# A change to a kernel

A Trainium2 kernel in Tile. Each change is traced through the code before it is run; then its result is given, and at the end why.

## The inputs

From the reference program:

~~~python
D_MODEL = 1024
BATCH = 1
SEQ = 128
DEPTH = 1
DEC_BATCH = 1
DEC_SEQ = 1024
PAST_LEN = 128
GRID_W = 64
MIX_WIDTH = D_MODEL
LRU_WIDTH = MIX_WIDTH // 2
LRU_BLOCKS = 8
LRU_BLOCK_W = LRU_WIDTH // LRU_BLOCKS
LRU_CONV_WIDTH = 4
LRU_CONV_PAD_LEFT = 2
LRU_C = 8.0
RET_WIDTH = MIX_WIDTH - LRU_WIDTH
RET_HEADS = 4
RET_HEAD_DIM = RET_WIDTH // RET_HEADS
RET_CHUNK = 128
IN_WIDTH = 2 * LRU_WIDTH + 4 * RET_WIDTH
FFN_HIDDEN = ((8 * D_MODEL // 3 + 127) // 128) * 128
FFN_CONV_WIDTH = 3
N_MOD = 6
EPS = 1e-6
kernel_name = 'hymba_rglru_retention_convffn_dit_step'
~~~

The reference program's inputs, by name, type and shape:

~~~text
x_prompt: float32 [1, 128, 1024]
x_sample: float32 [1, 1024, 1024]
state_lru_fw: float32 [1, 1, 512]
state_lru_bw: float32 [1, 1, 512]
state_ret_fw: float32 [1, 1, 4, 128, 128]
state_ret_bw: float32 [1, 1, 4, 128, 128]
c: float32 [1, 1024]
c_ctx: float32 [1024]
norm1_w: float32 [1, 1024]
w_mod: float32 [1, 1024, 6144]
b_mod: float32 [1, 6144]
w_in: float32 [1, 1024, 3072]
lru_conv_w: float32 [1, 4, 512]
lru_conv_b: float32 [1, 512]
lru_wa_fw: float32 [1, 8, 64, 64]
lru_ba_fw: float32 [1, 512]
lru_wx_fw: float32 [1, 8, 64, 64]
lru_bx_fw: float32 [1, 512]
lru_lambda_fw: float32 [1, 512]
lru_wa_bw: float32 [1, 8, 64, 64]
lru_ba_bw: float32 [1, 512]
lru_wx_bw: float32 [1, 8, 64, 64]
lru_bx_bw: float32 [1, 512]
lru_lambda_bw: float32 [1, 512]
ret_decay_fw: float32 [1, 4]
ret_decay_bw: float32 [1, 4]
ret_gn_w: float32 [1, 512]
w_out: float32 [1, 1024, 1024]
norm2_w: float32 [1, 1024]
ffn_w_gate: float32 [1, 1024, 2816]
ffn_w_up: float32 [1, 1024, 2816]
ffn_conv_w: float32 [1, 3, 3, 2816]
ffn_conv_b: float32 [1, 2816]
ffn_w_down: float32 [1, 2816, 1024]
final_norm_w: float32 [1024]
~~~

## The kernel

This version passes the check below. Parts that the changes do not touch are left out, as marked.

~~~python
import numpy as np
import concourse.bass as bass
import concourse.tile as tile
from concourse import mybir
F32 = mybir.dt.float32
F32R = mybir.dt.float32r
BF16 = mybir.dt.bfloat16
AF = mybir.ActivationFunctionType
ALU = mybir.AluOpType
MUL, ADD, SUB = ALU.mult, ALU.add, ALU.subtract
D = 1024
T = 1152
NB = 3
BW = 384
NT = 9
KD = 8
LW = 512
FH = 2816
NF = 22
EPS = 1e-6
U = T
# ... lines 22 to 33 stand in the diff
        self.v, self.i = views, -1
    def __call__(self):
        self.i += 1
        return self.v[self.i % len(self.v)]
def body(tc, I, O):
    nc = tc.nc
    V, S, G, PE, Q = nc.vector, nc.scalar, nc.gpsimd, nc.tensor, nc.sync
    from contextlib import ExitStack
    ctx = ExitStack()
    with ctx:
# ... lines 44 to 47 left out
        dp = ctx.enter_context(tc.tile_pool(name="dp", bufs=1, space=bass.MemoryType.DRAM))
        ps = pp.tile([128, 8, 512], F32, name="ps")
        ysc = dp.tile([NT, KD, 128, 128], F32, name="ysc")
        x2sc = dp.tile([NT, 128, D], F32, name="x2sc")
        rvec = dp.tile([2, 4, 128], F32, name="rvec")
        tvec = dp.tile([4, 256], F32, name="tvec")
        mrow = dp.tile([2, 2, D], F32, name="mrow")
        def new(n):
            uid[0] += 1
            return cp_.tile([128, n], F32, name="c%d" % uid[0])
        uid = [0]
        ident, par = new(128), new(NP)
        silu_c, Ac1, Bc1, Ac2, Bc2 = (new(16) for _ in range(5))
# ... lines 61 to 67 stand in the diff
            return wp.tile([128, 1024], F32R, name="wh", tag="wh", bufs=3)
        def wl():
            return wp.tile([128, 1024], F32R, name="wl", tag="wl", bufs=3)
        def wg():
            return wp.tile([128, 1024], F32, name="wg", tag="g", bufs=2)
        def wt():
            return wp.tile([128, 1024], F32, name="wt", tag="wt", bufs=2)
        def ht_(n=U, dt=F32R, name="h"):
            return hp.tile([128, n], dt, name=name, tag="h")
        pj = tc.tile_pool(name="pj", bufs=1)
        pq = pj.__enter__()
        def u_(name, n=U, dt=F32):
            return pq.tile([128, n], dt, name=name, tag="u", bufs=NU)
        def t_(name, n, bufs):
# ... lines 82 to 89 stand in the diff
            return ps[:, b0:b0 + NB, 0:BW]
        gb = Rot([0, 3])
        sbk = Rot([6, 7])
        def mm(out, l, r, start, stop):
            PE.matmul(out, l, r, start=start, stop=stop, skip_group_check=True)
        after = None
        def prep(src, n=1024, new=None):
            with tc.high_priority(offset=PREP):
                raw, h, l = (a()[:, :n] for a in new or (wr, wh, wl))
                with tc.issue_after(after) if after else ExitStack():
                    Q.dma_start(raw, src)
# ... lines 101 to 141 stand in the diff
        def x_norm(t):
            ss, rs = stat[:, t:t + 1], stat[:, 16 + t:17 + t]
            if t < DSQ:
                S.activation(mj(), xt[t], AF.Square, accum_out=ss)
            else:
                V.scalar_tensor_tensor(mj(), xt[t], 1.0, xt[t], MUL, MUL, accum_out=ss)
            V.tensor_scalar(ss, ss, 1.0 / D, EPS, MUL, ADD)
            G.tensor_tensor(rs, ss, mh[:, 0:1], ALU.pow)
            if t < XS:
                V.tensor_scalar(xt[t], xt[t], rs, None, MUL)
            else:
# ... lines 153 to 161 stand in the diff
            na, y, s, s2, p = (sm[:, 16 * i:16 * i + 16] for i in range(1, 6))
            V.tensor_scalar(na, lamdec, -1.0, None, MUL)
            V.tensor_tensor(na, na, lamdec, ALU.min)
            G.tensor_tensor(y, ecol[:, 0:16], na, ALU.pow)
            V.tensor_scalar(s, y, 2.0, None, ADD)
# ... lines 167 to 170 left out
            for n in (13, 11, 9, 7, 5, 3):
                V.scalar_tensor_tensor(p, p, 1.0 / n, s2, ADD, MUL)
            V.scalar_tensor_tensor(p, p, 1.0, s, ADD, MUL)
            V.tensor_scalar(na, lamdec, -1.0, 0.0, MUL, ALU.max)
            V.scalar_tensor_tensor(p, p, 2.0, na, MUL, ADD)
            V.tensor_scalar(negsp, p[:, 0:8], -8.0, None, MUL)
            V.tensor_scalar(halfsp, p[:, 0:8], 4.0, None, MUL)
            return p
# ... lines 179 to 277 stand in the diff
        V.tensor_copy(vec[:, 8:12], rcol[:, 0:4])
        V.tensor_copy(vec[:, 12:16], rcol[:, 16:20])
        b = sbk()
        PE.transpose(ps[0:16, b, 0:128], vec, ident)
        vrow = t_("so", 128, 1)
        V.tensor_copy(vrow[0:16, :], ps[0:16, b, 0:128])
        for i in range(2):
            Q.dma_start(tvec[:, i * 128:(i + 1) * 128], vrow[4 * i:4 * i + 4, :])
            Q.dma_start(rvec[i], vrow[8 + 4 * i:12 + 4 * i, :])
        def mtile(i, kind, c):
            if i in early:
                return early[i]
# ... lines 290 to 300 stand in the diff
                v = gcol[:, 8 * c:8 * c + 8]
                V.tensor_tensor(v, v, pc(P_BG + 8 * g, 8), ADD)
            b = sbk()
            PE.transpose(ps[0:16, b, 0:128], gcol, ident)
            S.activation(grow[0:16, 0:128], ps[0:16, b, 0:128], AF.Copy)
            Q.dma_start(mrow[g].rearrange("c (k n) -> (c k) n", n=128), grow[0:16, 0:128])
        todo = [(m, k) for m in (1, 2, 3) for k in range(KD)]
        def mod_step():
            if not todo:
                return
            m, k = todo.pop(0)
            with tc.high_priority(offset=PREP):
                mod_bg(m, k, (Bc2, Ac2, gcol)[m - 1], crow, mj(), wg(), True)
            if m == 1:
# ... lines 315 to 322 stand in the diff
            cw = [pc(P_CW + 4 * j + c) for j in range(4)]
            for j in (0, 1, 3):
                for lo, hi in ((0, 128), (128, T)):
                    s, e = (lo + 2 - j, hi) if j < 2 else (lo, hi - 1)
                    V.scalar_tensor_tensor(xc[:, s:e], lx[:, s + j - 2:e + j - 2], cw[j], xc[:, s:e], MUL, ADD)
            xh, xl = u_("xh", dt=F32R), u_("xl", dt=F32R)
            S.activation(xh, xc, AF.Copy)
            V.tensor_tensor(xl, xc, xh.bitcast(F32), SUB)
            yield
            gw = [a.rearrange("p (g m) -> p g m", m=128) for a in wgt]
            def gate(i, dst):
                g = gb()
                gemm_T(g, (gw[0][:, i, :], gw[1][:, i, :]), [xh], [xl])
                S.activation(b3(dst), psg(g), AF.Sigmoid, bias=pc(P_GB + 4 * i + c))
            bufs = []
            for d in range(2):
                bufs.append((u_("P"), u_("Q")))
# ... lines 340 to 342 left out
            for d in range(2):
                P, Qq = bufs[d]
                Tt = u_("T")
                ns, hs = negsp[:, 4 * d + c:4 * d + c + 1], halfsp[:, 4 * d + c:4 * d + c + 1]
                h0 = pc(P_H0 + 4 * d + c)
                S.activation(Tt, P, AF.Tanh, scale=hs)
                S.activation(P, P, AF.Exp, scale=ns)
                V.tensor_tensor(Qq, Qq, xc, MUL)
                V.scalar_tensor_tensor(Tt, P, 1.0, Tt, ADD, MUL)
                V.scalar_tensor_tensor(P, Tt, 2.0, Tt, SUB, MUL)
                S.activation(P, P, AF.Sqrt, scale=-1.0)
                V.tensor_scalar(Tt, Tt, -1.0, 1.0, MUL, ADD)
                V.tensor_tensor(Qq, Qq, P, MUL)
                if d == 0:
                    V.tensor_tensor_scan(P[:, 0:128], Tt[:, 0:128], Qq[:, 0:128], 0.0, MUL, ADD)
                    V.tensor_tensor_scan(P[:, 128:], Tt[:, 128:], Qq[:, 128:], h0, MUL, ADD)
                    V.tensor_copy(nlru[:, c:c + 1], P[:, 0:1])
                else:
                    V.tensor_tensor_scan(P[:, 0:128][:, ::-1], Tt[:, 0:128][:, ::-1], Qq[:, 0:128][:, ::-1],
                                         0.0, MUL, ADD)
                    V.tensor_tensor_scan(P[:, 128:][:, ::-1], Tt[:, 128:][:, ::-1], Qq[:, 128:][:, ::-1],
                                         h0, MUL, ADD)
                    V.tensor_copy(nlru[:, 4 + c:5 + c], P[:, 127:128])
            Pf, Pb = bufs[0][0], bufs[1][0]
            V.tensor_tensor(Pf, Pf, Pb, ADD)
            yield
            gl, = mtile(4 + c, "l", c)
            V.tensor_tensor(Pf, Pf, gl, MUL)
            Q.dma_start(ysc[:, 2 * c].rearrange("t p i -> p t i"), Pf.rearrange("p (t i) -> p t i", i=128))
            yield
        def ret(h):
            RK, = mtile(12 + h, "k", h)
# ... lines 375 to 381 stand in the diff
            for i in range(2):
                Q.dma_start(msk[:, 128 * (i + 1):128 * (i + 2)], rvec[i, h:h + 1].to_broadcast([128, 128]))
            mT, hf, hb = (msk[:, i * 128:(i + 1) * 128] for i in range(3))
# ... lines 385 to 418 stand in the diff
            RG, = mtile(20 + h, "g", h)
            yield
            for blk in range(3):
                b = sbk()
                for i in range(3):
                    t = 3 * blk + i
                    mm(ps[:, b, i * 128:(i + 1) * 128], tl(RK, t), tl(RQ, t), True, True)
                am, qf, qb = t_("am", BW, 1), t_("qf", BW, 1), t_("qb", BW, 1)
                r3 = lambda v: v.rearrange("p (c n) -> p c n", n=128)
                V.tensor_tensor(r3(am), r3(ps[:, b, 0:BW]), bc(mT[:, ::-1]), MUL)
                qs = RQ[:, blk * BW:(blk + 1) * BW]
# ... lines 430 to 436 stand in the diff
                    o = ps[:, bo, i * 128:(i + 1) * 128]
# ... lines 438 to 458 stand in the diff
                for i in range(3):
                    st = bnst[:, 6 * i:6 * i + 6]
                    V.bn_stats(st, ps[:, bo, i * 128:(i + 1) * 128])
                    V.bn_aggr(bnag[:, 2 * i:2 * i + 2], st)
                var, rstd = gsc[:, 0:3], gsc[:, 3:6]
                V.tensor_scalar(var, ag[:, :, 1], EPS, None, ADD)
                G.tensor_tensor(rstd, var, mh[:, 0:3], ALU.pow)
                for i in range(3):
                    V.tensor_scalar(tl(on, i), ps[:, bo, i * 128:(i + 1) * 128], bnag[:, 2 * i:2 * i + 1],
                                    rstd[:, i:i + 1], SUB, MUL)
                b = sbk()
                for i in range(3):
                    PE.transpose(ps[:, b, i * 128:(i + 1) * 128], tl(on, i), ident)
                sl = slice(blk * BW, (blk + 1) * BW)
                V.scalar_tensor_tensor(RG[:, sl], ps[:, b, 0:BW], pc(P_GN + h), RG[:, sl], MUL, MUL)
# ... lines 474 to 490 stand in the diff
        h2 = [fp.tile([128, KD, U], F32R, name="h2%d" % i) for i in range(2)]
        h2h, h2l = ([v[:, k, :] for k in range(KD)] for v in h2)
        woh = [ht_(D, name="woh") for _ in range(KD)]
        wol = [ht_(D, name="wol") for _ in range(KD)]
        Y = {}
        def y_load(t, part):
            if part == 0:
                Y[t] = (wh(), wl())
            y, (h, l) = wr(), Y[t]
            sl = slice(0, 768) if part == 0 else slice(768, 1024)
            ks = slice(0, 6) if part == 0 else slice(6, 8)
            Q.dma_start(y[:, sl].rearrange("p (k i) -> p k i", i=128), ysc[t, ks].rearrange("k p i -> p k i"))
            S.activation(h[:, sl], y[:, sl], AF.Copy)
            V.tensor_tensor(l[:, sl], y[:, sl], h[:, sl].bitcast(F32), SUB)
        def wo_prep(k):
            raw = wr()
            Q.dma_start(raw, I["wout"][k])
            S.activation(woh[k], raw, AF.Copy)
            G.tensor_tensor(wol[k], raw, woh[k].bitcast(F32), SUB)
        def nat(pair, xh, xl, w_h, w_l, first, last, hs=(0, 1)):
            for h in hs:
                for i, (a, w) in enumerate(((xh, w_h), (xh, w_l), (xl, w_h))):
                    mm(ps[:, pair + h, :], a, w[:, h * 512:(h + 1) * 512], first and i == 0, last and i == 2)
        def y_mm(t, k, pair):
            h, l = Y[t]
            sl = slice(k * 128, (k + 1) * 128)
            nat(pair, h[:, sl], l[:, sl], woh[k], wol[k], k == 0, k == KD - 1)
        def post(t, pair):
            xv = wr()
            Q.dma_start(xv, I["x"][t * 128:(t + 1) * 128])
            tm = wt()
            c = 0 if t == 0 else 1
            V.tensor_tensor(tm.rearrange("p (h n) -> p h n", h=2), ps[:, pair:pair + 2, :],
                            g1[c].rearrange("p (h n) -> p h n", h=2), MUL)
            V.tensor_tensor(xv, xv, tm, ADD)
            Q.dma_start(x2sc[t], xv)
            ss, rs = stat[:, t:t + 1], stat[:, 16 + t:17 + t]
            S.activation(tm, xv, AF.Square, accum_out=ss)
# ... lines 529 to 531 left out
            ht = fp.tile([128, KD, 128], F32, name="ht", tag="ht")
            for q in range(2):
# ... lines 534 to 537 left out
                for i in range(4):
                    k = 4 * q + i
                    S.activation(ht[:, k], ps[:, b, i * 128:(i + 1) * 128], AF.Identity,
                                 bias=Bc2[:, 8 * c + k:8 * c + k + 1], scale=Ac2[:, 8 * c + k:8 * c + k + 1])
# ... lines 542 to 571 left out
        acc = [ht_(D, F32, "acc") for t in range(NT)]
        A = [(ht_(name="ah"), ht_(name="al")) for _ in range(2)]
        gr, cvs = ht_(dt=F32, name="gr"), [ht_(dt=F32, name="cva") for _ in range(2)]
        rs3 = lambda v: v[:, 128:].rearrange("p (r c) -> p r c", c=64)
        def ffn_gate(n):
            cva = cvs[n % 2]
            w = prep(I["wffn"][n, 0])
            g = 0
            gemm_T(g, w, h2h, h2l)
            S.activation(b3(cva), psg(g), AF.Identity, bias=pc(P_FB + n), scale=pc(P_FW + 9 * n + 4))
            S.activation(b3(gr), psg(g), AF.Copy)
            gs, cs = rs3(gr), rs3(cva)
            for j in range(9):
                dr, dc = j // 3 - 1, j % 3 - 1
                if dr == 0 and dc == 0:
                    continue
                wt = pc(P_FW + 9 * n + j)
                rl, rh, cl, ch = max(0, -dr), 16 - max(0, dr), max(0, -dc), 64 - max(0, dc)
                o = cs[:, rl:rh, cl:ch]
                V.scalar_tensor_tensor(o, gs[:, rl + dr:rh + dr, cl + dc:ch + dc], wt, o, MUL, ADD)
                if dr == 0:
                    o = cva[:, max(0, -dc):128 - max(0, dc)]
                    V.scalar_tensor_tensor(o, gr[:, max(0, dc):128 - max(0, -dc)], wt, o, MUL, ADD)
            S.activation(cva, cva, AF.Gelu_apprx_tanh)
        def ffn_up(n):
            cva = cvs[n % 2]
            w = prep(I["wffn"][n, 1])
            g = 3
            gemm_T(g, w, h2h, h2l)
            with tc.high_priority(offset=150):
                V.tensor_tensor(b3(cva), b3(cva), psg(g), MUL)
            ah, al = A[n % 2] if n < NF - 1 else (h2h[0], h2l[0])
            S.activation(ah, cva, AF.Copy)
            V.tensor_tensor(al, cva, ah.bitcast(F32), SUB)
            return ah, al
        pf = Rot([6, 3, 0, 6, 3, 6, 0, 6, 0])
        AA = {}
        def down_mm(t, pair, n, w, first, last, hs=(0, 1)):
            ah, al = AA[n]
            sl = slice(t * 128, (t + 1) * 128)
            nat(pair, ah[:, sl], al[:, sl], w[0], w[1], first, last, hs)
        def hv(v):
            return v.rearrange("p (h n) -> p h n", h=2)
        def ffn_down(n):
            w = prep(I["wdown"][n])
            for t in range(NT):
                pair = pf()
                down_mm(t, pair, n, w, True, True)
                if n == 0:
                    V.tensor_copy(hv(acc[t]), ps[:, pair:pair + 2, :])
                else:
# ... lines 623 to 679 stand in the diff
    col = lambda a, n: np.asarray(a).reshape(n, 128).T
    d = {}
    d["x"] = np.concatenate([f["x_prompt"][0], f["x_sample"][0]], 0)
    par = np.zeros((128, NP), np.float32)
    def put(o, a):
        par[:, o:o + a.shape[1]] = a
    put(P_N1, col(f["norm1_w"][0], 8))
    put(P_N2, col(f["norm2_w"][0], 8))
    put(P_CW, col(f["lru_conv_w"][0], 16))
    put(P_CB, col(f["lru_conv_b"][0], 4))
    for i, n in enumerate(("lru_ba_fw", "lru_bx_fw", "lru_ba_bw", "lru_bx_bw")):
        put(P_GB + 4 * i, col(f[n][0], 4))
    for i, s in enumerate(("fw", "bw")):
# ... lines 693 to 696 left out
    bm = f["b_mod"][0].reshape(6, D)
    for i, m in enumerate((1, 0, 3, 4)):
        put(P_BM + 8 * i, col(bm[m], 8))
    put(P_FW, f["ffn_conv_w"][0].reshape(9, NF, 128).transpose(2, 1, 0).reshape(128, 9 * NF))
    put(P_FB, col(f["ffn_conv_b"][0], NF))
# ... lines 702 to 705 left out
    for i, m in enumerate((2, 5)):
        put(P_BG + 8 * i, col(bm[m], 8))
    put(P_C, np.stack([col(f["c_ctx"], 8), col(f["c"][0], 8)], 2).reshape(128, 16))
    d["par"] = par
    d["ident"] = np.eye(128, dtype=np.float32)
    wm = f["w_mod"][0].reshape(D, 6, 8, 128).transpose(1, 2, 3, 0)
    d["wm"] = wm[[1, 3, 4, 2, 5]]
    d["wms"] = f["w_mod"][0].reshape(8, 128, 6, 8, 128)[:, :, 0].transpose(2, 1, 0, 3).reshape(8, 128, 1024)
    d["wms"] = np.stack([wm[0][k] if k in DVE_SHIFT else d["wms"][k] for k in range(8)])
    d["crow"] = np.concatenate([f["c_ctx"], f["c"][0]]).reshape(1, 2 * D)
    d["win"] = f["w_in"][0].reshape(8, 128, 24, 128).transpose(2, 1, 0, 3).reshape(24, 128, 1024)
    d["wfirst"] = d["win"][list(FIRST)].reshape(4, 128, 4, 2, 128).transpose(2, 1, 3, 0, 4).reshape(4, 128, 1024)
    wg = np.zeros((4, 128, 4, 128), np.float32)
# ... lines 719 to 731 left out
def kernel(**inputs):
# ... lines 733 to 736 left out
    I = {n: nc.dram_tensor("in_" + n, a.shape, mybir.dt.from_np(a.dtype), kind="ExternalInput").ap()
         for n, a in arrays.items()}
    O = {n: nc.dram_tensor("out_" + n, s, F32, kind="ExternalOutput").ap() for n, s in _OUTS.items()}
# ... lines 740 to 746 left out
~~~

## The check

Each version is built for the chip and then run in the instruction-level simulator with its race detector on. The run must end, and the outputs must be finite and agree with the reference within bounds. A version can fail by a data race, a semaphore race, a deadlock, NaN or inf, wrong values, a read of memory that it has not written, or a refusal by the build. The simulator fills memory that was never written with NaN and refuses most reads of bytes that still belong to an earlier tile. Tile gives a tile its slot at its first write; tiles of one tag take their slots in the order in which the code first writes them, while other ready work may be reordered; a deadlock over slots is found when the kernel is built. The race detector takes semaphore waits and drains, with what follows from them, as order. Queue order serves between TensorE's matmuls and transposes, except in the row-tile case below; on another engine it does not order a compute instruction's write after an earlier compute instruction's read, whatever the distance. It also counts as data races, when nothing orders them, two engines on one PSUM bank and 32-partition quadrant, reads included; two matmuls from different row tiles of one tiling mode into one bank and quadrant; and two Pool instructions in which different Q7 cores both read or both write the same 16 partitions, the cores being counted from each operand's start partition. A wait on an engine's compute instruction covers its earlier compute instructions. Most reads of SBUF or PSUM bytes last written under another tensor's name are refused, padding included.

## Change 1, to the kernel above

~~~diff
--- before.py
+++ after.py
@@ -22,12 +22,17 @@
 P_N1, P_N2, P_CW, P_CB, P_GB, P_LAM, P_H0, P_GN = 0, 8, 16, 32, 36, 52, 385, 68
 P_BM, P_FW, P_FB, P_NE, P_DL, P_C, P_BG = 72, 104, 302, 324, 352, 353, 369
 NP = 393
-AFTER = 'm7'
-SEQ = 'w0 m1 m2 w1 m3 m4 w2 m5 w3 m6 x3 x4 m7 x5'
-RC, XS, BA = (0, 1), 9, True
-WARM, NU, DSQ, M0 = 12, 14, 9, 6
-DVE_SHIFT = (1, 4, 6)
-ORDER = ['LRLRRLRLRR', 'LRLLRRRRRL', 'LRRLLRRRLR', 'LRRRRRRLLL']
+AFTER = 'x2'
+SEQ = 'm0 x4 x5 w0 m1 m2 w1 m3 x6 m4 w2 m5 m6 m7 x7 w3 x8 e x0 x1 x2'
+RC, XS, BO = (1, 6), 9, (1, 2, 0)
+WARM, NU, DSQ, M0 = 12, 14, 9, 8
+XN, HLP, C0, CD, ET = ((0, 6), (1, 3)), (1, 1, 2), 6, 2, 5
+PA, PB = (), (0, 2, 4, 6)
+SHL = {(0, 4): (0,), (0, 5): (1,), (0, 6): (2,), (0, 7): (3,), (1, 0): (4,), (1, 1): (5,), (1, 2): (6,), (1, 3): (7,)}
+TORD = (1, 2, 3, 0, 4, 5, 6, 7, 8)
+DVE_SHIFT = (0, 1, 2, 3, 4, 5, 6, 7)
+ORDER = ("L0 R0 L0 R0 R0 L0 R0 R0 L0 R0 L1 R1 R1 L1 R1 R1 L1 R1 R1 L1 "
+         "R2 R2 L2 R2 R2 L2 R2 R2 L2 R3 R3 R3 R3 L3 R3 R3 L3 L2 L3 L3")
 FIRST = (0, 12, 16, 8)
 class Rot:
     def __init__(self, views):
@@ -61,7 +66,7 @@
         rcol, ecol = new(28), new(28)
         negsp, halfsp = new(8), new(8)
         stat, mh = new(32), new(8)
-        nlru, b1c, gcol = new(8), new(16), new(16)
+        nlru, b1c, gcol, mc = new(8), new(16), new(16), new(56)
         def wr():
             return wp.tile([128, 1024], F32, name="wr", tag="wr", bufs=4)
         def wh():
@@ -82,8 +87,8 @@
             return pq.tile([128, n], F32, name=name, tag=name, bufs=bufs)
         def pc(o, n=1):
             return par[:, o:o + n]
-        hh = [ht_(name="hh") for _ in range(KD)]
-        hl = [ht_(name="hl") for _ in range(KD)]
+        hh = [ht_(U + 2, name="hh") for _ in range(KD)]
+        hl = [ht_(U + 2, name="hl") for _ in range(KD)]
         def b3(v):
             return v.rearrange("p (b n) -> p b n", b=NB)
         def psg(b0):
@@ -101,41 +106,46 @@
                 S.activation(h, raw, AF.Copy)
                 G.tensor_tensor(l, raw, h.bitcast(F32), SUB)
             return h, l
-        def gemm_T(b0, w, xh, xl, blks=(0, 1, 2), ks=None):
+        def cols(b, shift):
+            return slice(b * BW, (b + 1) * BW) if not shift else slice(0 if b == 0 else 2 + b * BW, 2 + (b + 1) * BW)
+        def gemm_T(b0, w, xh, xl, shift=False):
             h, l = (a.rearrange("p (k m) -> p k m", m=128) for a in w)
             nk = len(xh)
-            for k in ks or range(nk):
+            for k in range(nk):
                 for i, (a, x) in enumerate(((h, xh), (h, xl), (l, xh))):
-                    for j, b in enumerate(blks):
-                        mm(ps[:, b0 + j, :BW], a[:, k, :], x[k][:, b * BW:(b + 1) * BW],
+                    for b in range(NB):
+                        o = slice(2 if shift and b else 0, BW + 2 if shift else BW)
+                        mm(ps[:, b0 + b, o], a[:, k, :], x[k][:, cols(b, shift)],
                            k == 0 and i == 0, k == nk - 1 and i == 2)
-        def silu_row(c, dst, new):
+        def row_load(c, new):
             row = new()[0:1, :]
             S.dma_start(row, I["crow"][:, c * D:(c + 1) * D])
+            return row
+        def silu_row(row, dst):
             S.activation(row, row, AF.Silu)
             G.partition_broadcast(dst, row)
             return dst
         xt, msc, msh = {}, {}, {}
         def x_load(t):
-            xt[t] = wg() if t < 2 else wr() if t == 2 else u_("xt", D)
+            n = len(xt)
+            xt[t] = u_("xt", D) if 3 <= n < 6 or n == 8 else wg() if n % 6 < 2 else wr()
             return Q.dma_start(xt[t], I["x"][t * 128:(t + 1) * 128])
         def mod_load(k):
-            msc[k], msh[k] = u_("msc", D), u_("msh", D)
-            Q.dma_start(msc[k], I["wm"][0, k])
-            return Q.dma_start(msh[k], I["wms"][k])
+            msc[k] = u_("msc", D)
+            return Q.dma_start(msc[k], I["wm"][0, k])
+        def shift_load(k):
+            msh[k] = wr()
+            return S.dma_start(msh[k], I["wms"][k])
         crow = [wt() for c in range(2)]
         zero = t_("msk", BW, 1)
         V.memset(zero, 0.0)
         for _ in range(WARM):
             mm(ps[:, 0, :BW], zero[:, 0:128], zero, True, True)
         S.dma_start(par, I["par"])
-        for c in range(2):
-            silu_row(c, crow[c], lambda: u_("row", D))
+        rows = [row_load(c, lambda: u_("row", D)) for c in (1, 0)]
+        silu_row(rows[0], crow[1])
         S.dma_start(ident, I["ident"])
-        x_load(0)
-        mod_load(0)
-        x_load(1)
-        x_load(2)
+        x_load(3 * BO[0])
         V.memset(ecol, float(np.e))
         V.memset(mh, -0.5)
         S.activation(silu_c, pc(P_C, 16), AF.Silu)
@@ -153,9 +163,6 @@
                 S.activation(xt[t], xt[t], AF.Copy, scale=rs)
         def mj():
             return pq.tile([128, D], BF16, name="mj")
-        with tc.high_priority(offset=300):
-            for t in range(3):
-                x_norm(t)
         def decays():
             sm = t_("am", BW, 1)
             lamdec = pc(P_LAM, 16)
@@ -179,99 +186,132 @@
         p = decays()
         def cond(v, k):
             return v.rearrange("p (c k) -> p c k", c=2)[:, :, k]
-        def mod_dot(dst, k, raw, rows, junk, pin=False):
-            for c in range(2):
-                i = V.scalar_tensor_tensor(junk if c == 0 else raw, raw, 1.0, rows[c], MUL, MUL,
+        def mod_dot(dst, k, raw, rows, junk, pin=False, cs=(1, 0), pool=()):
+            for c in cs:
+                if c in pool:
+                    G.tensor_tensor(raw, raw, rows[c], MUL)
+                    S.activation(raw, raw, AF.Copy, accum_out=dst[:, 8 * c + k:8 * c + k + 1])
+                    continue
+                i = V.scalar_tensor_tensor(junk if c == 1 else raw, raw, 1.0, rows[c], MUL, MUL,
                                            accum_out=dst[:, 8 * c + k:8 * c + k + 1])
-                if pin and c == 0:
+                if pin and c == 1:
                     tc.keep_in_program_order(i)
         V.tensor_scalar(b1c[:, 0:8], pc(P_BM, 8), 1.0, None, ADD)
         V.tensor_scalar(b1c[:, 8:16], pc(P_BM + 24, 8), 1.0, None, ADD)
         tb4 = Rot([4, 5, 6, 7])
-        def front(k, blk):
-            if blk == 0 and k not in DVE_SHIFT:
+        def scale(k, c):
+            mod_dot(Ac1, k, msc[k], crow, mj(), cs=(c,), pool=(0,) if k in PA else ())
+            a = Ac1[:, 8 * c + k:8 * c + k + 1]
+            V.tensor_scalar(a, a, b1c[:, k:k + 1], pc(P_N1 + k), ADD, MUL)
+        def shift(k):
+            if k in DVE_SHIFT:
+                mod_dot(Bc1, k, msh[k], crow, mj(), pool=(0,) if k in PB else ())
+                sh = cond(Bc1, k)
+            else:
                 b = tb4()
                 for j in range(KD):
                     mm(ps[0:2, b, 0:128], silu_c[:, 2 * j:2 * j + 2], msh[k][:, j * 128:(j + 1) * 128], j == 0, j == 7)
                 row = t_("sf", 128, 2)
                 S.activation(row[0:2, :], ps[0:2, b, 0:128], AF.Copy)
-            if blk == 0:
-                mod_dot(Ac1, k, msc[k], crow, mj())
-                V.tensor_scalar(cond(Ac1, k), cond(Ac1, k), b1c[:, k:k + 1], pc(P_N1 + k), ADD, MUL)
-                if k in DVE_SHIFT:
-                    mod_dot(Bc1, k, msh[k], crow, mj())
+                b = tb4()
+                PE.transpose(ps[:, b, 0:2], row[0:2, :], ident[0:2, 0:2])
+                sh = ps[:, b, 0:2]
+            bm = pc(P_BM + 8 + k)
+            S.activation(hh[k][:, 0:2], sh, AF.Identity, bias=bm)
+            V.scalar_tensor_tensor(hl[k][:, 0:2], sh, bm, hh[k][:, 0:2].bitcast(F32), ADD, SUB)
+        def front(k, i):
+            blk = BO[i]
+            if i == 0:
+                scale(k, 1)
             bt = tb4()
-            for i in range(3):
-                PE.transpose(ps[:, bt, i * 128:(i + 1) * 128], xt[3 * blk + i][:, k * 128:(k + 1) * 128], ident)
-            if blk == 0:
-                sh = cond(Bc1, k)
-                if k not in DVE_SHIFT:
-                    b = tb4()
-                    PE.transpose(ps[:, b, 0:2], row[0:2, :], ident[0:2, 0:2])
-                    sh = ps[:, b, 0:2]
-                if BA:
-                    S.activation(cond(Bc1, k), sh, AF.Identity, bias=pc(P_BM + 8 + k))
+            for j in range(3):
+                PE.transpose(ps[:, bt, j * 128:(j + 1) * 128], xt[3 * blk + j][:, k * 128:(k + 1) * 128], ident)
+            o = 2 + blk * BW
+            for c, lo, hi in ((0, 0, 128), (1, 128, BW)) if blk == 0 else ((1, 0, BW),):
+                sc = Ac1[:, 8 * c + k:8 * c + k + 1]
+                h = hh[k][:, o + lo:o + hi]
+                a = S.activation(h, ps[:, bt, lo:hi], AF.Copy, scale=sc)
+                with tc.issue_after(a.ins):
+                    for j in SHL.get((i, k), ()):
+                        shift_load(j)
+                if (k % 2 if HLP[i] == 2 else HLP[i]):
+                    if c == 0 or blk:
+                        th = t_("kb", BW, 2)
+                    S.activation(th[:, lo:hi], ps[:, bt, lo:hi], AF.Copy, scale=sc)
+                    G.tensor_tensor(hl[k][:, o + lo:o + hi], th[:, lo:hi], h.bitcast(F32), SUB)
                 else:
-                    V.tensor_scalar(cond(Bc1, k), sh, pc(P_BM + 8 + k), None, ADD)
-            th = t_("kb", BW, 2)
-            o = blk * BW
-            for c, lo, hi in ((0, 0, 128), (1, 128, BW)) if blk == 0 else ((1, 0, BW),):
-                be, sc = (v[:, 8 * c + k:8 * c + k + 1] for v in (Bc1, Ac1))
-                S.activation(hh[k][:, o + lo:o + hi], ps[:, bt, lo:hi], AF.Identity, bias=be, scale=sc)
-                if blk == 0:
-                    S.activation(th[:, lo:hi], ps[:, bt, lo:hi], AF.Identity, bias=be, scale=sc)
-                else:
-                    V.tensor_scalar(th[:, lo:hi], ps[:, bt, lo:hi], sc, be, MUL, ADD)
-            sl = slice(o, o + BW)
-            (G if blk == 0 else V).tensor_tensor(hl[k][:, sl], th, hh[k][:, sl].bitcast(F32), SUB)
-        def m_evac(kind, c, dst):
-            def f(src, lo, hi):
-                d = b3(dst[0])[:, lo:hi]
-                if kind == "x":
-                    S.activation(d, src, AF.Identity, bias=pc(P_CB + c), scale=pc(P_CW + 8 + c))
-                    S.activation(b3(dst[1])[:, lo:hi], src, AF.Copy)
-                elif kind == "k":
-                    S.activation(d, src, AF.Copy, scale=128.0 ** -0.5)
-                else:
-                    S.activation(d, src, {"l": AF.Gelu_apprx_tanh, "g": AF.Silu}.get(kind, AF.Copy))
-            return f
+                    V.scalar_tensor_tensor(hl[k][:, o + lo:o + hi], ps[:, bt, lo:hi], sc, h.bitcast(F32), MUL, SUB)
+            if i == 0 and k == ET:
+                for dst in [d for v in early.values() for d in v]:
+                    V.tensor_copy(dst[:, 0:1], Ac1[:, 8 + k:9 + k])
+            if i == 0 and 0 <= k - CD < C0:
+                scale(k - CD, 0)
+            if i == 1:
+                if k >= C0:
+                    scale(k, 0)
+                shift(k)
+        def m_const(i, kind, c, src):
+            d = mc[:, 2 * i:2 * i + 2]
+            S.activation(d, src, AF.Copy, scale=128.0 ** -0.5 if kind == "k" else 1.0)
+            if kind != "x":
+                return [d]
+            e = mc[:, 48 + 2 * c:50 + 2 * c]
+            V.tensor_scalar(e, d, pc(P_CW + 8 + c), pc(P_CB + c), MUL, ADD)
+            return [e, d]
+        def m_func(kind, c):
+            f = {"l": AF.Gelu_apprx_tanh, "g": AF.Silu}.get(kind, AF.Identity)
+            sc = 128.0 ** -0.5 if kind == "k" else 1.0
+            return ((f, pc(P_CW + 8 + c)), (f, 1.0)) if kind == "x" else ((f, sc),)
         PREP = 0
         wf = []
         def wf_load(p):
             wf.append(prep(I["wfirst"][p], new=None if p < 3 else [lambda dt=dt: u_("wf", D, dt) for dt in (F32, F32R, F32R)]))
         def gemm_first(k, blk):
             h, l = (v.rearrange("p (k j m) -> p k j m", k=2, j=4)[:, k % 2] for v in wf[k // 2])
-            sl = slice(blk * BW, (blk + 1) * BW)
+            sl = cols(blk, True)
             for j in range(4):
                 for i, (w, x) in enumerate(((h, hh), (h, hl), (l, hh))):
-                    mm(ps[:, j, :BW], w[:, j], x[k][:, sl], k == 0 and i == 0, k == KD - 1 and i == 2)
+                    mm(ps[:, j, 2 if blk else 0:BW + 2], w[:, j], x[k][:, sl], k == 0 and i == 0, k == KD - 1 and i == 2)
+        early = {}
         for a in SEQ.split():
-            ld = {"w": wf_load, "m": mod_load, "x": x_load}[a[0]](int(a[1]))
+            if a == "e":
+                for i, kind in zip(FIRST, "xkvq"):
+                    early[i] = [u_(kind + "0") for _ in range(2 if kind == "x" else 1)]
+                continue
+            ld = {"w": wf_load, "m": mod_load, "s": shift_load, "x": x_load}[a[0]](int(a[1]))
             after = ld.ins if a == AFTER else after
+        with tc.high_priority(offset=300):
+            for j in range(3):
+                x_norm(3 * BO[0] + j)
         front(0, 0)
-        early = {}
-        for blk in range(3):
+        silu_row(rows[1], crow[0])
+        evac = []
+        for n, blk in enumerate(BO):
             for k in range(KD):
                 if k < KD - 1:
-                    front(k + 1, blk)
-                elif blk < 2:
-                    front(0, blk + 1)
+                    front(k + 1, n)
+                elif n < 2:
+                    front(0, n + 1)
                 gemm_first(k, blk)
-                if (blk, k) == (0, 6):
-                    for t in range(3, NT):
-                        if t not in xt:
-                            x_load(t)
-                        x_norm(t)
-                if (blk, k) == RC:
+                if (n, k) in XN:
+                    for j in range(3):
+                        x_norm(3 * BO[n + 1] + j)
+                if (n, k) == RC:
                     ne = pc(P_NE, 28).rearrange("p (i h) -> p i h", h=4)
                     rc = rcol.rearrange("p (i h) -> p i h", h=4)
                     V.scalar_tensor_tensor(rc[:, 0:3], ne[:, 0:3], -1.0, p[:, None, 8:12].to_broadcast([128, 3, 4]), MUL, MUL)
                     V.scalar_tensor_tensor(rc[:, 3:7], ne[:, 3:7], -1.0, p[:, None, 12:16].to_broadcast([128, 4, 4]), MUL, MUL)
-                    G.tensor_tensor(rcol, ecol, rcol, ALU.pow)
+                    tc.keep_in_program_order(G.tensor_tensor(rcol, ecol, rcol, ALU.pow))
             for j, (i, kind) in enumerate(zip(FIRST, "xkvq")):
-                if blk == 0:
-                    early[i] = [u_(kind + "0") for _ in range(2 if kind == "x" else 1)]
-                m_evac(kind, 0, early[i])(ps[:, j:j + 1, :BW], blk, blk + 1)
+                cs = m_const(i, kind, 0, ps[:, j, 0:2]) if blk == 0 else None
+                for e, (dst, (f, sc)) in enumerate(zip(early[i], m_func(kind, 0))):
+                    if blk:
+                        ev = S.activation(dst[:, blk * BW:(blk + 1) * BW], ps[:, j, 2:BW + 2], AF.Copy, scale=sc)
+                    else:
+                        S.activation(dst[:, 0:128], ps[:, j, 2:130], f, bias=cs[e][:, 0:1], scale=sc)
+                        S.activation(dst[:, 128:BW], ps[:, j, 130:BW + 2], f, bias=cs[e][:, 1:2], scale=sc)
+                        V.tensor_scalar(dst[:, BW:], dst[:, BW:], cs[e][:, 1:2], None, ADD)
+            evac.append(ev.ins)
         vec = t_("sf", 128, 2)[:, 0:16]
         V.tensor_scalar(vec[:, 0:4], rcol[:, 4:8], pc(P_DL), None, ADD)
         V.tensor_copy(vec[:, 4:8], rcol[:, 12:16])
@@ -290,11 +330,16 @@
             dst = [u_(kind) for _ in range(2 if kind == "x" else 1)]
             w = prep(I["win"][i])
             g = gb()
-            gemm_T(g, w, hh, hl)
-            m_evac(kind, c, dst)(psg(g), 0, 3)
+            gemm_T(g, w, hh, hl, True)
+            cs = m_const(i, kind, c, ps[:, g, 0:2])
+            for e, (d, (f, sc)) in enumerate(zip(dst, m_func(kind, c))):
+                S.activation(d[:, 0:128], ps[:, g, 2:130], f, bias=cs[e][:, 0:1], scale=sc)
+                S.activation(d[:, 128:BW], ps[:, g, 130:BW + 2], f, bias=cs[e][:, 1:2], scale=sc)
+                S.activation(b3(d)[:, 1:], ps[:, g + 1:g + NB, 2:BW + 2], f, bias=cs[e][:, 1:2], scale=sc)
             return dst
         def mod_bg(m, k, dst, rows, junk, raw, pin=False):
-            Q.dma_start(raw, I["wm"][m, k])
+            with tc.issue_after(after) if after and m < 4 else ExitStack():
+                Q.dma_start(raw, I["wm"][m, k])
             mod_dot(dst, k, raw, rows, junk, pin)
         def mod_gate(g, grow):
             for c in range(2):
@@ -315,8 +360,6 @@
                 V.tensor_scalar(cond(Bc2, k), cond(Bc2, k), pc(P_BM + 16 + k), None, ADD)
             elif m == 2:
                 V.tensor_scalar(cond(Ac2, k), cond(Ac2, k), b1c[:, 8 + k:9 + k], pc(P_N2 + k), ADD, MUL)
-            elif k == 7:
-                mod_gate(0, t_("so", 128, 1))
         def lru(c):
             wgt = prep(I["wgate"][c], 512)
             xc, lx = mtile(c, "x", c)
@@ -375,7 +418,7 @@
             yield
             RV, = mtile(16 + h, "v", h)
             yield
-            RKF, RVN, RSB = (u_(n) for n in ("rkf", "rvn", "rsb"))
+            RVN, RSB, RSF = (u_(n) for n in ("rvn", "rsb", "rsf"))
             msk = t_("msk", BW, 1)
             tv = tvec[h:h + 1, :]
             Q.dma_start(msk[:, 0:128], bass.AP(tensor=tv.tensor, offset=tv.offset, ap=[[1, 128], [1, 128]]))
@@ -385,34 +428,46 @@
             bc = lambda a: a[:, None, :].to_broadcast([128, 3, 128])
             tf, tb = rcol[:, 4 + h:5 + h], rcol[:, 20 + h:21 + h]
             gf, gbk = rcol[:, 8 + h:9 + h], rcol[:, 24 + h:25 + h]
-            SB = RSB.rearrange("p (c e) -> p c e", e=128)
+            SB, SF = (v[:, 0:1024].rearrange("p (c e) -> p c e", e=128) for v in (RSB, RSF))
             Q.dma_start(SB[:, 7], I["sret"][1, h])
-            sf = t_("sf", 128, 2)
-            Q.dma_start(sf, I["sret"][0, h])
+            Q.dma_start(SF[:, 0], I["sret"][0, h])
             tl = lambda v, t: v[:, t * 128:(t + 1) * 128]
             for blk in (2, 1, 0):
                 b = sbk()
                 for i in range(3):
                     PE.transpose(ps[:, b, i * 128:(i + 1) * 128], tl(RK, 3 * blk + i), ident)
-                kb = t_("kb", BW, 2)
+                kb, kf = t_("kb", BW, 2), t_("qf", BW, 1)
                 S.activation(kb, ps[:, b, 0:BW], AF.Copy, scale=tb)
-                S.activation(RKF[:, blk * BW:(blk + 1) * BW], ps[:, b, 0:BW], AF.Copy, scale=tf)
+                S.activation(kf, ps[:, b, 0:BW], AF.Copy, scale=tf)
                 b = sbk()
                 for i in range(3):
                     PE.transpose(ps[:, b, i * 128:(i + 1) * 128], tl(RV, 3 * blk + i), ident)
                 S.activation(RVN[:, blk * BW:(blk + 1) * BW], ps[:, b, 0:BW], AF.Copy)
-                for t in (3 * blk + 2, 3 * blk + 1, 3 * blk):
-                    c = t - 1
-                    if c == 0:
-                        continue
-                    b = sbk()
-                    mm(ps[:, b, 0:128], tl(kb, t % 3), tl(RVN, t), True, True)
+                ts = range(3 * blk, min(3 * blk + 3, 8))
+                bb, bf = sbk(), sbk()
+                for i in range(3):
+                    if 3 * blk + i != 1:
+                        mm(ps[:, bb, i * 128:(i + 1) * 128], tl(kb, i), tl(RVN, 3 * blk + i), True, True)
+                for t in ts:
+                    mm(ps[:, bf, t % 3 * 128:t % 3 * 128 + 128], tl(kf, t % 3), tl(RVN, t), True, True)
+                for i in (2, 1, 0):
+                    c = 3 * blk + i - 1
+                    kv = ps[:, bb, i * 128:(i + 1) * 128]
                     if c > 0:
-                        V.scalar_tensor_tensor(SB[:, c - 1], SB[:, c], gbk, ps[:, b, 0:128], MUL, ADD)
-                    else:
+                        V.scalar_tensor_tensor(SB[:, c - 1], SB[:, c], gbk, kv, MUL, ADD)
+                    elif c < 0:
                         so = t_("so", 128, 1)
-                        V.tensor_copy(so, ps[:, b, 0:128])
+                        V.tensor_copy(so, kv)
                         Q.dma_start(O["nret_bw"][h], so)
+                lo = max(ts[0], 1)
+                S.activation(SF[:, lo:ts[-1] + 1], ps[:, bf, lo % 3 * 128:(ts[-1] % 3 + 1) * 128].rearrange(
+                    "p (c e) -> p c e", e=128), AF.Copy)
+                if blk == 0:
+                    so = t_("so", 128, 1)
+                    S.activation(so, ps[:, bf, 0:128], AF.Copy)
+                    Q.dma_start(O["nret_fw"][h], so)
+            for c in range(7):
+                V.scalar_tensor_tensor(SF[:, c + 1], SF[:, c], gf, SF[:, c + 1], MUL, ADD)
             yield
             RQ, = mtile(8 + h, "q", h)
             yield
@@ -430,7 +485,6 @@
                 V.tensor_tensor(r3(qf), r3(qs), bc(hf), MUL)
                 V.tensor_tensor(r3(qb), r3(qs), bc(hb), MUL)
                 bo = sbk()
-                bk = None
                 for i in range(3):
                     t = 3 * blk + i
                     c = t - 1
@@ -438,21 +492,7 @@
                     mm(o, tl(am, i), tl(RVN, t), True, c < 0)
                     if c >= 0:
                         mm(o, tl(qb, i), SB[:, c], False, False)
-                        mm(o, tl(qf, i), sf, False, True)
-                    if c == 7:
-                        continue
-                    if bk is None:
-                        bk = sbk()
-                    kv = ps[:, bk, i * 128:(i + 1) * 128]
-                    mm(kv, tl(RKF, t), tl(RVN, t), True, True)
-                    if c >= 0:
-                        s_new = t_("sf", 128, 2)
-                        V.scalar_tensor_tensor(s_new, sf, gf, kv, MUL, ADD)
-                        sf = s_new
-                    else:
-                        so = t_("so", 128, 1)
-                        V.tensor_copy(so, kv)
-                        Q.dma_start(O["nret_fw"][h], so)
+                        mm(o, tl(qf, i), SF[:, c], False, True)
                 on = t_("kb", BW, 2)
                 bnst, bnag, gsc = t_("bnst", 18, 2), t_("bnag", 6, 2), t_("gsc", 6, 2)
                 ag = bnag.rearrange("p (c n) -> p c n", n=2)
@@ -474,17 +514,17 @@
                 Q.dma_start(ysc[3 * blk:3 * blk + 3, 2 * h + 1].rearrange("t p i -> p t i"),
                             RG[:, sl].rearrange("p (t i) -> p t i", i=128))
             yield
-        for c in range(4):
-            L, R = lru(c), ret(c)
-            PREP = 500 if c else 100
-            for i, g in enumerate(ORDER[c]):
-                next(L if g == "L" else R)
-                if 10 * c + i >= M0:
-                    mod_step()
-                if 4 not in early:
-                    early[4] = mtile(4, "l", 0)
+        gens = {"LR"[i] + str(c): f(c) for c in range(4) for i, f in enumerate((lru, ret))}
+        for i, g in enumerate(ORDER.split()):
+            PREP = 500 if i >= 10 else 100
+            next(gens[g])
+            if i >= M0:
+                mod_step()
+            if 4 not in early:
+                early[4] = mtile(4, "l", 0)
         assert not todo
         Q.dma_start(O["nlru"], nlru)
+        mod_gate(0, t_("so", 128, 1))
         g1 = [wg(), wg()]
         pj.__exit__(None, None, None)
         fp = ctx.enter_context(tc.tile_pool(name="fp", bufs=1))
@@ -623,57 +663,79 @@
                     with tc.high_priority(offset=150):
                         V.tensor_tensor(hv(acc[t]), hv(acc[t]), ps[:, pair:pair + 2, :], ADD)
         ffn_gate(0)
-        for n in range(NF):
+        AA[0] = ffn_up(0)
+        ffn_gate(1)
+        ffn_down(0)
+        ffn_gate(2)
+        AA[1] = ffn_up(1)
+        for n in range(2, NF):
             if n + 1 < NF:
                 ffn_gate(n + 1)
-            if 0 < n < NF - 2:
+            if n < NF - 2:
                 ffn_down(n - 1)
             AA[n] = ffn_up(n)
-            if n == 1:
-                crow2 = [silu_row(c, wt(), wr) for c in range(2)]
-            if 2 <= n < 10:
-                mod_bg(4, n - 2, gcol, crow2, fp.tile([128, D], BF16, name="mj2", tag="ht"), wr())
-            if n == 10:
+            if n == 2:
+                crow2 = [silu_row(row_load(c, wr), wt()) for c in range(2)]
+            if 3 <= n < 11:
+                mod_bg(4, n - 3, gcol, crow2, fp.tile([128, D], BF16, name="mj2", tag="ht"), wr())
+            if n == 11:
                 mod_gate(1, wt())
                 g2 = [wg(), wg()]
                 for c in range(2):
                     Q.dma_start(g2[c], mrow[1, c:c + 1].to_broadcast([128, D]))
         fnw = wt()
         Q.dma_start(fnw, I["fnw"].to_broadcast([128, D]))
-        last = [prep(I["wdown"][n]) for n in range(NF - 3, NF)]
-        def out_tile(t, halves):
-            c = 0 if t == 0 else 1
+        def last_prep(n, h, l, fold):
+            raw = wr()
+            Q.dma_start(raw, I["wdown"][n])
+            if fold:
+                V.tensor_tensor(raw, raw, g2[1], MUL)
+            S.activation(h, raw, AF.Copy)
+            (G if fold else V).tensor_tensor(l, raw, h.bitcast(F32), SUB)
+            return h, l
+        def x2_add(t):
+            x2 = wr()
+            Q.dma_start(x2, x2sc[t])
+            G.tensor_tensor(acc[t], acc[t], g2[0 if t == 0 else 1], MUL)
+            G.tensor_tensor(acc[t], acc[t], x2, ADD)
+        def out_tile(t, w):
             pair = pf()
-            w = D // halves
+            halves = 1 if t < NT - 1 else 2
             ss, rs = stat[:, t:t + 1], stat[:, 16 + t:17 + t]
             part = stat[:, 30:32]
             for h in range(halves):
                 for i in range(3):
-                    down_mm(t, pair, NF - 3 + i, last[i], i == 0, i == 2, (0, 1) if halves == 1 else (h,))
-                sl = slice(h * w, (h + 1) * w)
+                    down_mm(t, pair, NF - 3 + i, w[i], i == 0, i == 2, (0, 1) if halves == 1 else (h,))
+                sl = slice(0, D) if halves == 1 else slice(h * 512, (h + 1) * 512)
                 p = ps[:, pair:pair + 2, :] if halves == 1 else ps[:, pair + h:pair + h + 1, :]
                 v = lambda a: a[:, sl].rearrange("p (h n) -> p h n", n=512)
-                tm = wr()
                 with tc.high_priority(offset=150):
-                    V.tensor_tensor(v(tm), p, v(g2[c]), MUL)
-                V.tensor_tensor(acc[t][:, sl], acc[t][:, sl], tm[:, sl], ADD)
-                S.activation(tm[:, sl], acc[t][:, sl], AF.Square, accum_out=ss if halves == 1 else part[:, h:h + 1])
+                    if t == 0:
+                        tm = wr()
+                        V.tensor_tensor(v(tm), p, v(g2[0]), MUL)
+                        V.tensor_tensor(acc[t], acc[t], tm, ADD)
+                    else:
+                        V.tensor_tensor(v(acc[t]), v(acc[t]), p, ADD)
+                S.activation(cvs[0][:, sl], acc[t][:, sl], AF.Square,
+                             accum_out=ss if halves == 1 else part[:, h:h + 1])
             if halves > 1:
                 V.tensor_tensor(ss, part[:, 0:1], part[:, 1:2], ADD)
             V.tensor_scalar(ss, ss, 1.0 / D, EPS, MUL, ADD)
             G.tensor_tensor(rs, ss, mh[:, 0:1], ALU.pow)
             dst = O["yp"] if t == 0 else O["ys"][(t - 1) * 128:t * 128]
             for h in range(halves):
-                sl = slice(h * w, (h + 1) * w)
+                sl = slice(0, D) if halves == 1 else slice(h * 512, (h + 1) * 512)
                 V.scalar_tensor_tensor(acc[t][:, sl], acc[t][:, sl], rs, fnw[:, sl], MUL, MUL)
                 Q.dma_start(dst[:, sl], acc[t][:, sl])
-        for t in range(NT):
-            x2 = wr()
-            Q.dma_start(x2, x2sc[t])
-            G.tensor_tensor(acc[t], acc[t], g2[0 if t == 0 else 1], MUL)
-            G.tensor_tensor(acc[t], acc[t], x2, ADD)
-        for t in range(NT):
-            out_tile(t, 1 if t < NT - 1 else 2)
+        last = [last_prep(n, wh(), wl(), True) for n in range(NF - 3, NF)]
+        tiles = TORD
+        for t in tiles[:4]:
+            x2_add(t)
+        last0 = [last_prep(NF - 3 + i, h2h[1 + i][:, :D], h2l[1 + i][:, :D], False) for i in range(3)]
+        for t in tiles[4:]:
+            x2_add(t)
+        for t in tiles:
+            out_tile(t, last if t else last0)
 _OUTS = {"yp": (128, D), "ys": (1024, D), "nlru": (128, 8), "nret_fw": (4, 128, 128), "nret_bw": (4, 128, 128)}
 def _pack(inputs):
     f = {k: np.asarray(v, dtype=np.asarray(v).dtype) for k, v in inputs.items()}
~~~

### Trace

1. The hunks, in order.
   - Constants: new BO, XN, SHL, SEQ, ORDER and TORD; all eight shifts are now in `DVE_SHIFT`.
   - `mc` [128,56] added; `hh`/`hl` widen to 1154 columns.
   - `gemm_T` gains shifted columns. Row, x and shift loads are redistributed over tags `u`, `g`, `wr`.
   - `front` moves the bias into two extra columns. The first projection runs blocks 1, 2, 0 in banks 0-3, transposes in 4-7.
   - `mtile` adds constants at evacuation; `mod_bg` gets an ordering edge; `mod_gate(0)` moves after the loop.
   - `ret` stores all forward states in RSF, replacing RKF and the `sf` chain.
   - One flat ORDER. The FFN is re-pipelined; the tail folds g2 into the last three weights.

2. `u` slots, NU = 14. Is there a slot deadlock? First writes in code order: row, row, m0, m1, m2, m3, x6, m4, m5, m6, m7, x7 (12), the three `wf` tiles of w3 (15), x8 (16), x2 (17: `len(xt)` is 8). Early tiles come last, first written at `k == ET` in front(5,0): five, so 22. Eight frees are needed. The rows give two (`silu_row(rows[0]...)`, `silu_row(rows[1]...)`). `scale(k - CD, 0)` at front 2..7 of i=0 is the last read of msc0..5: six. That makes eight, and w3's raw tile adds one more. None of these reads depends on an early tile; the early tiles are first needed by the evacuation after gemm_first(7,1). The copies at front(5,0) precede scale(3,0) in text, but other ready VectorE work may be reordered past them, and tag order binds only first writes. No cycle.

3. `g` and `wr`. x3, x4 take `g` (n=0,1); x5 takes `wr`; x6..x8 take `u`; x0, x1 (n=6,7) take `g` and wait for the transposes of front(7,0), which need nothing later on the sync queue: w0..w3 and m0..m7 precede x0 in SEQ. `wr` has 4 slots: x5 and the raws of w0, w1, w2. Shifts 0-2 follow the raws; shift 3 at (0,7) follows x5, whose last transpose is in front(7,0). Shift 4, at (1,0), needs shift(0), which runs later in that same front. Its release includes a ScalarE `S.activation(raw, raw, AF.Copy, accum_out=...)` (0 is in PB) textually after the DMA on ScalarE. Could the DMA block it? The edge `tc.issue_after(a.ins)` only puts the DMA after the evacuation; the activation is ready without it, and the DMA waits for a slot in the scheduler. No cycle. SHL covers 0..7 once each.

4. Are the new columns written before reading? `hh[k][:, 0:2]` and `hl[k][:, 0:2]` are written by `shift(k)` at i=1. Blocks 1 and 2 read `cols(1)` = 386:770 and `cols(2)` = 770:1154. Only block 0 reads 0:386, at n=2. front(k,2) writes 2:386 for block 0, with Ac1 for c=0 from scale(0..5,0) at i=0 and scale(6,7) at i=1. Every column has a writer. Outputs: block 0 fills 0:386, others 2:386, within 512 fp32 of a bank. The first matmul per bank has start, so skipped columns 0:2 are never read there.

5. Algebra. h is now x̂·A with no bias; columns 0, 1 carry the two shift vectors, since `cond(Bc1,k)` gives c=0, 1. Kind x: `e = d*cw + cb`, evacuated with scale cw; the second output adds d. Kind k scales both. Kinds l and g add the constant before Gelu/Silu. Early tiles are only x, k, v, q, linear, so blocks 1 and 2 written first may get `dst[:, BW:] + cs[e][:, 1:2]` at n=2. mc indices: 2·23+1 = 47, then 48..55. This agrees.

6. `th` is allocated `if c == 0 or blk`: block 0 allocates at c=0 and fills both ranges. In the non-Pool branch VectorE reads the bank that ScalarE reads too; Tile orders same-bank pairs. GpSimd reads only SBUF (`th`, `h`; in PB `raw` and `rows`), as the Trainium skill's PSUM page demands.

7. `x_norm`: tiles 3,4,5 before front(0,0); 6,7,8 at (0,6); 0,1,2 at (1,3). front(0,1) comes at (0,7) and front(0,2) at (1,7). All precede use.

8. `ret` forward. Block 2: ts = 6,7; banks bb and bf are 6 and 7 in some order. SF[6:8] comes from columns 0:256. Block 1: SF[3:6]. Block 0: lo=1, SF[1:3] from 128:384, and t=0 goes to nret_fw. With SF[0] from sret, the loop c=0..6 gives SF[c+1] = gf·SF[c] + kv(c+1), the old recurrence. Block 2, t=8 reads SF[7]. Backward: c=7..1 writes SB[6..0]; t=1 has no matmul and c=0 no read; c=-1 stores nret_bw. The unwritten slot i=1 of block 0 is not read. kf and qf share a one-slot tag; each is consumed before the next.

9. ORDER: every L appears 4 times and every R 6, as before; lines 340-342 are left out, but the old strings give the same counts. At the widest new overlap (L2 holding Pf, R3 at five tiles, L3 at four) ten slots are live, under 14. 24 mod steps fit in the 32 trips from M0=8. `mod_gate(0)` follows them and precedes the g1 allocations; gcol is reused only by m=4 in the FFN.

10. FFN. gate0, up0, gate1, down0, gate2, up1, then n=2: gate3 (cvs1, after up1 read it), down1, up2 (A[0], after down0). Last: down(18) at n=19, up(20) into A[0] after it, up(21) into h2h[0]. Tiles 19, 20, 21 remain for the tail. crow2 at n=2 and mod k=0..7 at n=3..10, whose last reads free the `wt` slots, precede mod_gate(1) at n=11.

11. Tail. wdown rows have the output along the free axis, so raw·g2[1] folds correctly; acc·g2 + x2 + p suits t≥1. t=0 uses unfolded last0 and multiplies by g2[0]. last0 occupies h2h/h2l[1..3][:, :1024], not [0], which holds AA[21]; those tensors were last read by ffn_up(21), so Tile orders the overwrite. `cvs[0]` as Square output is dead after up(20). For t=8, halves 512 wide, `p` is [128,1,512] and `part` columns 30, 31 miss rs (at most 24).

12. Space: `h` grows 8 bytes per tile before padding and `mc` 224 bytes; RSF replaces RKF. The pool totals are in left-out lines, so a sum cannot be formed. Scalars as APs with AF.Copy already occur in x_norm, so that operand form builds.

13. Weighing. No step reached a fault. The riskiest new access is the early tiles' slot claim against msc0..5, closed by `if i == 0 and 0 <= k - CD < C0: scale(k - CD, 0)`, which meets the eight frees. Next is the read of constant columns, closed by `shift(k)` at i=1 before block 0. The remaining doubt is space and unseen lines. The expected result is a pass.

Verdict before the run: it passes the check (chance of passing: 83 in 100).

### Result

The version passed the check.

## Why change 1 passed

A near version read memory that it had not written, or went out of bounds:

~~~text
RuntimeError: Attempt to read data for sbuf tensor c4_78 (id: 9) accessed memory that's uninitialized
~~~

From that version to this one:

~~~diff
--- before.py
+++ after.py
@@ -24,9 +24,9 @@
 NP = 393
 AFTER = 'x2'
-SEQ = 'm0 x4 x5 w0 m1 m2 w1 m3 x6 m4 w2 m5 m6 w3 m7 e x7 x8 x0 x1 x2'
+SEQ = 'm0 x4 x5 w0 m1 m2 w1 m3 x6 m4 w2 m5 m6 m7 x7 w3 x8 e x0 x1 x2'
 RC, XS, BO = (1, 6), 9, (1, 2, 0)
-WARM, NU, DSQ, M0 = 12, 14, 9, 6
-XN, HLP, C0, CD, ET = ((0, 6), (1, 3)), (2, 1, 1), 8, 1, 5
-PA, PB = (), (6,7)
+WARM, NU, DSQ, M0 = 12, 14, 9, 8
+XN, HLP, C0, CD, ET = ((0, 6), (1, 3)), (1, 1, 2), 6, 2, 5
+PA, PB = (), (0, 2, 4, 6)
 SHL = {(0, 4): (0,), (0, 5): (1,), (0, 6): (2,), (0, 7): (3,), (1, 0): (4,), (1, 1): (5,), (1, 2): (6,), (1, 3): (7,)}
 TORD = (1, 2, 3, 0, 4, 5, 6, 7, 8)
@@ -118,7 +118,9 @@
                         mm(ps[:, b0 + b, o], a[:, k, :], x[k][:, cols(b, shift)],
                            k == 0 and i == 0, k == nk - 1 and i == 2)
-        def silu_row(c, dst, new):
+        def row_load(c, new):
             row = new()[0:1, :]
             S.dma_start(row, I["crow"][:, c * D:(c + 1) * D])
+            return row
+        def silu_row(row, dst):
             S.activation(row, row, AF.Silu)
             G.partition_broadcast(dst, row)
@@ -141,5 +143,6 @@
             mm(ps[:, 0, :BW], zero[:, 0:128], zero, True, True)
         S.dma_start(par, I["par"])
-        silu_row(1, crow[1], lambda: u_("row", D))
+        rows = [row_load(c, lambda: u_("row", D)) for c in (1, 0)]
+        silu_row(rows[0], crow[1])
         S.dma_start(ident, I["ident"])
         x_load(3 * BO[0])
@@ -282,5 +285,5 @@
                 x_norm(3 * BO[0] + j)
         front(0, 0)
-        silu_row(0, crow[0], lambda: u_("row", D))
+        silu_row(rows[1], crow[0])
         evac = []
         for n, blk in enumerate(BO):
@@ -331,6 +334,7 @@
             cs = m_const(i, kind, c, ps[:, g, 0:2])
             for e, (d, (f, sc)) in enumerate(zip(dst, m_func(kind, c))):
-                S.activation(b3(d), ps[:, g:g + NB, 2:BW + 2], f, bias=cs[e][:, 1:2], scale=sc)
                 S.activation(d[:, 0:128], ps[:, g, 2:130], f, bias=cs[e][:, 0:1], scale=sc)
+                S.activation(d[:, 128:BW], ps[:, g, 130:BW + 2], f, bias=cs[e][:, 1:2], scale=sc)
+                S.activation(b3(d)[:, 1:], ps[:, g + 1:g + NB, 2:BW + 2], f, bias=cs[e][:, 1:2], scale=sc)
             return dst
         def mod_bg(m, k, dst, rows, junk, raw, pin=False):
@@ -672,5 +676,5 @@
             AA[n] = ffn_up(n)
             if n == 2:
-                crow2 = [silu_row(c, wt(), wr) for c in range(2)]
+                crow2 = [silu_row(row_load(c, wr), wt()) for c in range(2)]
             if 3 <= n < 11:
                 mod_bg(4, n - 3, gcol, crow2, fp.tile([128, D], BF16, name="mj2", tag="ht"), wr())
~~~

The place where it could most easily have broken is the `c = 0` half of `Ac1`. Block 0 is normalised last (`BO` is `(1, 2, 0)`), and `front(k, 2)` scales its first 128 tokens by `Ac1[:, 8 * c + k:8 * c + k + 1]` with `c = 0`. Those columns have two writers in `front`: `if i == 0 and 0 <= k - CD < C0: scale(k - CD, 0)` and, at `i == 1`, `if k >= C0: scale(k, 0)`. With `C0, CD` at `6, 2`, fronts 2 to 7 write columns 0 to 5, and the second pass writes 6 and 7. All eight precede `front(0, 2)`.

The near version had `8, 1`. Fronts 1 to 7 wrote columns 0 to 6; `k >= 8` never held, so column 7 had no writer and `front(7, 2)` read it. Counting `new()` calls, `ident` and `par` are the first two tensors, `silu_c` the third, `Ac1` the fourth: the `c4` of the message. The message gives the tensor, not the column or instruction; the column follows from the loop. The rule, from the code, is that `C0 + CD` may not exceed `KD`, or the tail is skipped by both branches. Refusal of the unwritten read is the message's.

On a chip. No chip run of this version is shown, and a pass in the simulator leaves that open.

The trace in hindsight. The forecast was right. Step 4 decided it: "scale(0..5,0) at i=0 and scale(6,7) at i=1" is the full coverage that the near version lacked, though step 13 ranked other accesses as riskier. Step 9 is false in "At the widest new overlap ... ten slots are live": at the second advance of L2, `xc`, `xh`, `xl` and two `P`, `Q` pairs make seven beside R2's five (`RK`, `RVN`, `RSB`, `RSF`, `RQ`), twelve, still under 14. Step 13 says one `scale` line "meets the eight frees"; it gives six, the two rows the rest. Step 9's yield count leaned on left-out lines, and step 12 formed no space total. Step 4's "has start, so" gives no reason: columns 0:2 go unread because the evacuations of blocks 1 and 2 begin at column 2. Step 12 rests its operand form on a line of `x_norm` that never runs, since `XS` and `NT` are both 9; the form is borne out instead by `S.activation(kb, ps[:, b, 0:BW], AF.Copy, scale=tb)` in `ret`, which the passing kernel already had. The pass settles both doubts, slots and space, for the build.

To carry over. When a loop's work is split between two passes by an offset and a count, list every index each pass writes and check that their union covers all later reads, the last index included.
